# A change to a kernel

A Trainium2 kernel in raw Bass for eight cores. Each change is traced through the code before it is run; then its result is given, and at the end why.

## The inputs

From the reference program:

~~~python
D_MODEL = 1024
BATCH = 16
SEQ = 2048
DEPTH = 2
A_HEADS = 8
A_NOPE = 64
A_ROPE = 32
A_V = 64
A_Q_LORA = 256
A_KV_LORA = 128
ROPE_THETA = 10000.0
Q_BLOCK = 128
B_HEADS = 8
B_HEAD_DIM = 64
B_GROUPS = ((128, 1), (512, 4), (2048, 16))
C_HEADS = 8
C_KV_HEADS = 2
C_HEAD_DIM = 64
C_RADIUS = 128
N_BUCKETS = 32
MAX_DISTANCE = 1024
D_FF_DENSE = 2816
N_EXPERTS = 8
TOP_K = 2
D_FF_EXPERT = 3584
N_BRANCH = 3
EPS = 1e-6
NEG_INF = -1e30
A_COLS = A_Q_LORA + A_KV_LORA + A_ROPE
B_COLS = 3 * B_HEADS * B_HEAD_DIM
C_COLS = (C_HEADS + 2 * C_KV_HEADS) * C_HEAD_DIM
G_COLS = N_BRANCH * D_MODEL
IN_COLS = A_COLS + B_COLS + C_COLS + G_COLS
kernel_name = 'hybrid_gated_mla_dilated_swa_moe_encoder'
def setup_inputs(seed: int = 0) -> dict:
    key = jax.random.key(seed)
    ks = iter(jax.random.split(key, 32))
    n_dense = (DEPTH + 1) // 2
    n_moe = DEPTH // 2
    L = DEPTH
    def nrm(shape, scale):
        return jax.random.normal(next(ks), shape, jnp.float32) * scale
    def gain(shape):
        return 1.0 + nrm(shape, 0.05)
    return {
        'x': nrm((BATCH, SEQ, D_MODEL), 1.0),
        'norm1_g': gain((L, D_MODEL)),
        'w_in': nrm((L, D_MODEL, IN_COLS), D_MODEL ** -0.5),
        'q_norm_g': gain((L, A_Q_LORA)),
        'w_uq': nrm((L, A_Q_LORA, A_HEADS * (A_NOPE + A_ROPE)), A_Q_LORA ** -0.5),
        'kv_norm_g': gain((L, A_KV_LORA)),
        'w_ukv': nrm((L, A_KV_LORA, A_HEADS * (A_NOPE + A_V)), A_KV_LORA ** -0.5),
        'sink_logit': nrm((L, C_HEADS), 0.5),
        'rel_bias': nrm((N_BUCKETS, B_HEADS + C_HEADS), 0.5),
        'w_branch_a': nrm((L, A_HEADS * A_V, D_MODEL), (A_HEADS * A_V) ** -0.5),
        'w_branch_b': nrm((L, B_HEADS * B_HEAD_DIM, D_MODEL), (B_HEADS * B_HEAD_DIM) ** -0.5),
        'w_branch_c': nrm((L, C_HEADS * C_HEAD_DIM, D_MODEL), (C_HEADS * C_HEAD_DIM) ** -0.5),
        'w_out': nrm((L, D_MODEL, D_MODEL), D_MODEL ** -0.5),
        'norm2_g': gain((L, D_MODEL)),
        'ffn_w_gate': nrm((n_dense, D_MODEL, D_FF_DENSE), D_MODEL ** -0.5),
        'ffn_w_up': nrm((n_dense, D_MODEL, D_FF_DENSE), D_MODEL ** -0.5),
        'ffn_w_down': nrm((n_dense, D_FF_DENSE, D_MODEL), D_FF_DENSE ** -0.5),
        'router_w': nrm((n_moe, D_MODEL, N_EXPERTS), D_MODEL ** -0.5),
        'exp_w_gate': nrm((n_moe, N_EXPERTS, D_MODEL, D_FF_EXPERT), D_MODEL ** -0.5),
        'exp_w_up': nrm((n_moe, N_EXPERTS, D_MODEL, D_FF_EXPERT), D_MODEL ** -0.5),
        'exp_w_down': nrm((n_moe, N_EXPERTS, D_FF_EXPERT, D_MODEL), D_FF_EXPERT ** -0.5),
        'final_g': gain((D_MODEL,)),
    }
~~~

## The kernel

This version passes the check below. Parts that the changes do not touch are left out, as marked.

~~~python
import math
from contextlib import ExitStack
import numpy as np
import concourse.bass as bass
import concourse.mybir as mybir
from concourse.bass_utils import run_bass_kernel_spmd
F32 = mybir.dt.float32
BF16 = mybir.dt.bfloat16
I32 = mybir.dt.int32
AF = mybir.ActivationFunctionType
ALU = mybir.AluOpType
AX = mybir.AxisListType
S = 2048
D = 1024
KC = 8
NT = 4
TW = 512
# ... lines 18 to 20 left out
C0 = 1952
# ... lines 22 to 26 left out
GW = 2048
# ... lines 28 to 33 left out
NG = DFE // 512
# ... lines 35 to 45 left out
def _interval(ap):
# ... lines 47 to 50 left out
    lo = hi = ap.offset % ap.ap[0][0]
# ... lines 52 to 61 left out
class Prog:
# ... lines 63 to 73 left out
        self.waited = {}
# ... lines 75 to 78 left out
    def _new_sem(self, name):
        s = self.stack.enter_context(self.nc.semaphore(name))
        self.sems.append(s)
# ... lines 82 to 84 left out
        for (sp, lo, hi) in ivs:
# ... lines 86 to 137 left out
    def retire(self, groups):
        self.gen += 1
        for k in [k for k in self.state if k[0] in groups]:
            st = self.state.pop(k)
            for t in list(st[1]) + ([st[0]] if st[0] is not None else []):
                for (sp, lo, hi) in t[4]:
                    d = self.dead.setdefault(sp, {})
                    o = d.get((lo, hi, t[0]))
                    if o is None or o[1] < t[1]:
                        d[(lo, hi, t[0])] = t
    def op(self, eng, fn, reads=(), writes=(), aps=()):
# ... lines 149 to 156 left out
        self.ops[eng].append((fn, waits, self.eng_sem[eng], 1))
        self._update(tok, reads, writes)
    def dma(self, eng, fn, slot, reads=(), writes=(), aps=()):
        ivs = frozenset(v for v in map(_interval, aps) if v is not None)
        waits = self._deps(eng, reads, writes, ivs)
        slot.count += 16
        tok = (slot.sem, slot.count, eng, True, ivs)
        self.ops[eng].append((fn, waits, slot.sem, 16))
        self._update(tok, reads, writes)
    def wait_all(self, eng, keys):
        waits = self._deps(eng, keys, ())
        self.ops[eng].append((None, waits, None, 0))
    def load_flags(self, aps, key):
        for eng in ENGS:
            waits = self._deps(eng, [key], ())
            for b, ap in aps:
                self.ops[eng].append((ap, waits, "flag", b))
# ... lines 174 to 222 left out
def _const_tables():
# ... lines 224 to 235 left out
    mult = np.zeros((16, 4, 512), np.float32)
# ... lines 237 to 240 left out
    mult = mult.reshape(16, GW)
    ident = np.eye(128, dtype=np.float32)
    return rope, oh, mult, ident
def build(nseq=NSEQ, dbg=None, stop=99, do_tables=True, xp=0, flags=()):
    nc = bass.Bass("TRN2", target_bir_lowering=False)
    def din(name, shape, dt=F32):
        return nc.dram_tensor(name, list(shape), dt, kind="ExternalInput").ap()
# ... lines 248 to 275 left out
    ebf_d = [nc.dram_tensor("ebf%d" % i, [NE * NG * 128, 4096], BF16, kind="Internal").ap() for i in range(3)]
# ... lines 277 to 280 left out
    gtab_d = nc.dram_tensor("gtab", [16, GW], BF16, kind="Internal").ap()
    tabb_d = nc.dram_tensor("tabb", [128, 8 * 640], BF16, kind="Internal").ap()
    tabc_d = nc.dram_tensor("tabc", [128, 8 * 384], BF16, kind="Internal").ap()
# ... lines 284 to 287 left out
    with ExitStack() as st:
        P = Prog(nc, st)
        def sb(name, shape, dt):
            return st.enter_context(nc.sbuf_tensor(name, list(shape), dt))
        xT = sb("xT", [128, KC, S], F32)
        hT = sb("hT", [128, KC, S], BF16)
        arena = sb("arena", [128, 49152], BF16)
        wx = sb("wx", [128, 7168], BF16)
# ... lines 296 to 303 left out
        psall = st.enter_context(nc.psum_tensor("ps", [128, 4096], F32))
        ps = [psall[:, i * 512:(i + 1) * 512] for i in range(8)]
        def cv(off, n, dt=BF16):
            if dt == BF16:
                return arena[:, off:off + n]
            return arena[:, off:off + 2 * n].bitcast(F32)
        slots = {}
        def slot(name):
            if name not in slots:
                slots[name] = Slot(P, name)
            return slots[name]
        PSK = [("PS", i) for i in range(8)]
        def mm(out, lhsT, rhs, start, stop, reads, writes):
            P.op("pe", lambda e: e.matmul(out, lhsT=lhsT, rhs=rhs, start=start, stop=stop), reads, writes, (lhsT, rhs))
        def tr(out, in_, reads, writes):
            P.op("pe", lambda e: e.transpose(out, in_, ident[:]), reads, writes, (in_,))
        def act(out, in_, func, reads, writes, scale=None, bias=None, accum=None):
            kw = {}
            if accum is not None:
                kw["accum_out"] = accum
            if scale is not None:
                kw["scale"] = scale
            if bias is not None:
                kw["bias"] = bias
            P.op("act", lambda e: e.activation(out=out, in_=in_, func=func, **kw), reads, writes, (out, in_) + ((accum,) if accum is not None else ()))
        def cp(eng, out, in_, reads, writes):
            if eng == "act":
                P.op("act", lambda e: e.activation(out=out, in_=in_, func=AF.Copy), reads, writes, (out, in_))
            else:
                P.op(eng, lambda e: e.tensor_copy(out=out, in_=in_), reads, writes, (out, in_))
        def tt(out, in0, in1, op, reads, writes, eng="dve"):
            P.op(eng, lambda e: e.tensor_tensor(out=out, in0=in0, in1=in1, op=op), reads, writes, (out, in0, in1))
# ... lines 336 to 348 left out
        def memset(eng, ap, val, writes):
            P.op(eng, lambda e: e.memset(ap, val), (), writes, (ap,))
        def dma(eng, out, in_, sl, reads, writes):
            P.dma(eng, lambda e: e.dma_start(out=out, in_=in_), sl, reads, writes, (out, in_))
# ... lines 353 to 361 left out
        def precast(n):
            for _ in range(n):
                if precast_todo:
                    w, r = precast_todo.pop(0)
                    src = exp_src[w][r * 128:(r + 1) * 128, :].rearrange("p (a c) -> (p a) c", c=2048)
                    dst = ebf_d[w][r * 128:(r + 1) * 128, :].rearrange("p (a c) -> (p a) c", c=2048)
# ... lines 368 to 381 left out
        U = 24576
# ... lines 383 to 387 left out
        R = U + 15872
# ... lines 389 to 426 left out
        def tables_load(h):
            for g, (w, off, back, at) in enumerate(TBG):
                row = (h + 8 * (g == 3)) * GW + g * 512 + 256
                src = bass.AP(gtab_d.tensor, row - back, [[1, 128], [1, w]])
                dma("sp", wx[:, at:at + w], src, slot("tbw%d" % g), [("D", "gtab", j) for j in range(4)], [("T", "tbw", g)])
        def tables_head(h):
            tbb = wx[:, 4640:5280]
            tbc = wx[:, 5280:5664]
            for g, (w, off, back, at) in enumerate(TBG):
                view = wx[:, at:at + w][:, w - 1::-1]
                out = tbc if g == 3 else tbb[:, off:off + w]
                if g == 0:
                    view = view.rearrange("p (a r) -> p r a", r=4)
                    out = out.rearrange("p (r a) -> p r a", r=4)
                cp("pool", out, view, [("T", "tbw", g)], [("T", "tb", g)])
            dma("sp", tabb_d[:, h * 640:(h + 1) * 640], tbb, slot("tabb"), [("T", "tb", g) for g in range(3)], [("D", "tabb", h)])
            dma("sp", tabc_d[:, h * 384:(h + 1) * 384], tbc, slot("tabc"), [("T", "tb", 3)], [("D", "tabc", h)])
        def attention(Q, K, V, scale, h, qkeys, kkeys, vkey, ychunk0, fillers=()):
# ... lines 445 to 448 left out
            fillers = list(fillers)
            nfill = len(fillers)
            steps = [(qt, k2) for qt in range(NT) for k2 in range(8)]
            queue = []
            done = 0
            def pv_one():
                b, k2, qt = queue.pop(0)
                ob = 4 + qt % 2
                for k in range(2):
                    mm(ps[ob][:, :], V[:, 2 * k2 + k, :], Pt[b][:, k * 512:(k + 1) * 512], k2 + k == 0, k2 == 7 and k == 1,
                       [("A", "Pt", b), vkey], [PSK[ob]])
                if k2 == 7:
                    qsl = slice(qt * TW, (qt + 1) * TW)
                    recip(rd[nr, :], ps[ob][dr, :], [PSK[ob]], [("W", "rd")])
                    tt(yT[nr, chunk, qsl], ps[ob][nr, :], rd[nr, :], ALU.mult, [PSK[ob], ("W", "rd")],
                       [("Y", chunk, qt, parity)] + YX)
            for si, (qt, k2) in enumerate(steps):
                b = si % 3
                s0 = 2 * (si % 2)
                for k in range(2):
                    kb = 2 * k2 + k
# ... lines 470 to 472 left out
                if si % 8 == 4 and h < 7:
                    P.wait_all("pool", [("A", "Pt", b)])
                    precast(1)
                queue.append((b, k2, qt))
                if len(queue) > 2:
                    pv_one()
                if done < nfill and done * len(steps) < (si + 1) * nfill:
                    fillers[done]()
                    done += 1
            while queue:
                pv_one()
        def early_a(l, part=None):
            rope = arena[:, 8192:12288].bitcast(F32)
            Wq = cv(R, 2048).rearrange("p (k h c) -> p k h c", k=2, h=8)
            Wkv = cv(R + 2048, 1024)
            Wa = cv(R + 3072, 3072).rearrange("p (k c) -> p k c", k=8)
            Wkpe = cv(R + 6144, 1024).rearrange("p (k c) -> p k c", k=8)
            Wvb = arena[:, 0:4096].rearrange("p (k c) -> p k c", k=8)
            win = w_in_d[l].rearrange("(k p) c -> p k c", p=128)
            if part != 1:
                dma("pool", Wa, win[:, :, 0:384], slot("Wa"), [], [("B", "Wa")])
                dma("pool", Wkpe[:, :, 0:96], win[:, :, 320:416], slot("Wkpe"), [], [("B", "Wkpe", 0)])
                dma("pool", Wkpe[:, :, 96:112], win[:, :, 400:416], slot("Wkpe"), [], [("B", "Wkpe", 1)])
                dma("pool", Wkpe[:, :, 112:128], win[:, :, 384:400], slot("Wkpe"), [], [("B", "Wkpe", 2)])
            if part != 0:
                dma("sp", rope, c_rope_d, slot("rope"), [], [("Y", "rope")])
                dma("pool", Wvb, win[:, :, B0 + 1024:B0 + 1536], slot("Wvb"), [], [("Y", "Wvb")])
                wuq = w_uq_d[l].rearrange("(k p) (h c) -> p k h c", p=128, h=8)
                for kc in range(2):
                    dma("pool", Wq[:, kc, :, 0:96], wuq[:, kc, :, :], slot("Wq%d" % kc), [], [("B", "Wq", 3 * kc + 0)])
# ... lines 503 to 509 stand in the diff
            sqA = arena[:, 18432:19968].rearrange("p (c t) -> p c t", c=3)
            sdA = arena[:, 19968:22016].bitcast(F32).rearrange("p (c t) -> p c t", c=2)
            kt1 = arena[:, 22016:23040].bitcast(F32)
            kt2 = arena[:, 23040:24064].bitcast(F32)
            Wq = cv(R, 2048).rearrange("p (k h c) -> p k h c", k=2, h=8)
            Wkv = cv(R + 2048, 1024)
            Wa = cv(R + 3072, 3072).rearrange("p (k c) -> p k c", k=8)
            Wkpe = cv(R + 6144, 1024).rearrange("p (k c) -> p k c", k=8)
            Wvb = arena[:, 0:4096].rearrange("p (k c) -> p k c", k=8)
            vst = [arena[:, 4096 + i * 768:4864 + i * 768] for i in range(2)]
            memset("pool", Vb[0][:, :, 64:128], 1.0, [("A", "V", 0)])
            memset("pool", Vb[1][:, :, 0:64], 1.0, [("A", "V", 1)])
            for i in range(2):
                memset("pool", vst[i].rearrange("p (q c) -> p q c", q=4)[:, :, 64:128], 1.0, [("Y", "vst1", i)])
            for t in range(NT):
                tsl = slice(t * TW, (t + 1) * TW)
                hk = [("H", kc, t) for kc in range(KC)]
                for c in range(3):
                    for kc in range(KC):
                        mm(ps[c][:, :], Wa[:, kc, c * 128:(c + 1) * 128], hT[:, kc, tsl], kc == 0, kc == KC - 1,
                           [("B", "Wa"), hk[kc]], [PSK[c]])
                for kc in range(KC):
                    mm(ps[3][:, :], Wkpe[:, kc, :], hT[:, kc, tsl], kc == 0, kc == KC - 1, [("B", "Wkpe", 0), ("B", "Wkpe", 1), ("B", "Wkpe", 2), hk[kc]], [PSK[3]])
                for c in range(3):
                    act(sqA[:, c, :], ps[c][:, :], AF.Square, [PSK[c]], [("Y", "sqA", c)])
# ... lines 535 to 561 left out
            def proj_chunks(h):
                hb = h % 2
                voff = 64 if hb else 0
                chunks = []
                def mk_t(t):
                    def f():
                        tsl = slice(t * TW, (t + 1) * TW)
                        for kc in range(2):
                            mm(ps[6][:, :], Wq[:, kc, h, :], qnT[:, kc, tsl], kc == 0, kc == 1,
                               [("B", "Wq", x) for x in range(3 * kc, 3 * kc + 3)] + [("Y", "qnT", kc, t)], [PSK[6]])
                        tt(Qb[hb][:, tsl], ps[6][:, :], rope[:, tsl], ALU.mult, [PSK[6], ("Y", "rope")], [("A", "Q", hb, t)])
                        mm(ps[7][0:64, :], Wkv[:, h * 128:h * 128 + 64], kvnT[:, tsl], True, True,
                           [("B", "Wkv"), ("Y", "kvnT", t)], [PSK[7]])
                        cp(EVAC, Kb[hb][0:64, tsl], ps[7][0:64, :], [PSK[7]], [("A", "K", hb, t)])
                    return f
                def mk_v(half):
                    def f():
                        bank = 6 + half
                        pv = ps[bank][:, :].rearrange("p (b c) -> p b c", b=8)
                        for j in range(8):
                            tb = half * 8 + j
                            mm(pv[:, j, :], kvnT[:, tb * 128:(tb + 1) * 128], Wkv[:, h * 128 + 64:h * 128 + 128], True, True,
                               [("B", "Wkv"), ("Y", "kvnT", tb // 4)], [PSK[bank]])
                        cp(EVAC, Vb[hb][:, half * 8:half * 8 + 8, voff:voff + 64], pv, [PSK[bank]], [("A", "V", hb)])
                    return f
                for t in range(NT):
                    chunks.append(mk_t(t))
                for half in range(2):
                    chunks.append(mk_v(half))
                return chunks
            for c in proj_chunks(0):
                c()
            if first:
# ... lines 595 to 608 stand in the diff
            tabs = [cv(20736 + i * 1280, 1280).rearrange("p (h c) -> p h c", h=2) for i in range(2)]
# ... lines 610 to 618 stand in the diff
                for w in range(2):
# ... lines 620 to 650 stand in the diff
                        units.append(mk(w, t))
                return units
# ... lines 653 to 661 stand in the diff
                    pv = []
# ... lines 663 to 669 stand in the diff
                        qk = []
                        pv = []
                        for k in range(2):
                            j = 2 * j2 + k
                            lo = max(0, 128 * j - 64)
                            hi = min(512, 128 * j + 192)
# ... lines 676 to 682 stand in the diff
                    pv = []
                    for k in range(2):
                        kb = 2 * k2 + k
                        a0 = 32 * kb - 16
                        lo = max(0, a0)
                        hi = min(512, a0 + 64)
                        qv = bass.AP(Q.tensor, Q[rows, 64 + a0:64 + a0 + 1].offset, [list(Q[rows, 0:1].ap[0]), [512, 4], [1, 64]])
# ... lines 690 to 696 stand in the diff
                nr = slice(64 * (h % 2), 64 * (h % 2) + 64)
                dr = slice(64 - 64 * (h % 2), 128 - 64 * (h % 2))
                chunk = 4 + h // 2
                for r in range(4):
                    rd_ = rdb[r % 2]
                    act(rd_[nr, :], ps[r][dr, :], AF.Ln, [PSK[r]], [("W", "rdb", r % 2)])
                    act(rd_[nr, :], rd_[nr, :], AF.Exp, [("W", "rdb", r % 2)], [("W", "rdb", r % 2)], scale=-1.0)
                    tt(yT[nr, chunk, r::4], ps[r][nr, :], rd_[nr, :], ALU.mult, [PSK[r], ("W", "rdb", r % 2)],
                       [("Y", chunk, r, h % 2)])
            queue = []
            def pv_one():
                h, b, pv, last = queue.pop(0)
                i = (h // 2) % 2
                for n_, (o, v, r, oc, pc, first) in enumerate(pv):
                    mm(ps[r][:, oc], v, Pb[b][:, pc], first, last and n_ >= len(pv) - 4,
# ... lines 712 to 723 stand in the diff
                    units = proj_units(h // 2 + 1)
                steps = head_steps(h)
# ... lines 726 to 732 stand in the diff
                    n += 1
                    for (oc, kk, qq) in qk:
                        mm(ps[sbk][:, oc], kk, qq, True, True, qkk, [PSK[sbk]])
                    act(Pb[b], ps[sbk][:, :], AF.Exp, [PSK[sbk]], [("A", "Pb", b)], scale=0.125)
                    pvw = Pb[b].rearrange("p (n c) -> p n c", n=nb)
                    tt(pvw, pvw, tab, ALU.mult, [("A", "Pb", b), ("Y", "tabs", i)], [("A", "Pb", b)])
                    queue.append((h, b, pv, si == len(steps) - 1))
# ... lines 740 to 766 stand in the diff
                    dma("pool", Wq[q % 2][:, :, w * 64:(w + 1) * 64], win[:, :, c0:c0 + 64], slot("Wcq%d_%d" % (q % 2, w)), [], [("A", "Wcq", q % 2, w)])
            def proj_q(q):
                i = q % 2
                def mk(t):
                    def f():
                        for kc in range(KC):
                            mm(ps[7][:, :], Wq[i][:, kc, :], hT[:, kc, t * TW:(t + 1) * TW], kc == 0, kc == KC - 1,
                               [("A", "Wcq", i, 0), ("A", "Wcq", i, 1), ("H", kc, t)], [PSK[7]])
                        cp("dve", Qc[i][:, 128 + t * TW:128 + (t + 1) * TW], ps[7][:, :], [PSK[7]], [("A", "Q", i, t)])
                    return f
# ... lines 777 to 787 stand in the diff
                        mm(ps[bank][:, j * 128:(j + 1) * 128], hT[:, kc, tb * 128:(tb + 1) * 128], Wkv[:, kc, 128:256], kc == 0, kc == KC - 1,
# ... lines 789 to 800 stand in the diff
                di = slice(64 - 64 * (h // 4), 128 - 64 * (h // 4))
                chunk = 8 + h // 2
                col = l * 8 + h
                rd_ = rdc[n % 2]
                rk = ("A", "rdc", n % 2)
                act(rd_[ni, :], ps[bank][di, :], AF.Ln, [PSK[bank], ("C", "esink")], [rk], bias=esink[di, col:col + 1])
                act(rd_[ni, :], rd_[ni, :], AF.Exp, [rk], [rk], scale=-1.0)
                tt(yT[nr, chunk, t * TW:(t + 1) * TW], ps[bank][ni, :], rd_[ni, :], ALU.mult, [PSK[bank], rk], [("Y", chunk, t, h % 2)])
            queue = []
            fin = [0]
            def pv_one():
                hi_, h, w, b, k2 = queue.pop(0)
                for k in range(2):
                    kb = 2 * k2 + k
                    segs = []
                    for qb in range(max(0, kb - 1), min(16, kb + 2)):
                        if segs and segs[-1][0] // 4 == qb // 4 and (qb <= kb or kb == 0):
                            segs[-1][1] = qb + 1
                        else:
                            segs.append([qb, qb + 1])
                    for (s0, s1) in segs:
                        st_ = kb == 0 or (kb % 4 == 3 and s0 == kb + 1)
                        bank = (hi_ * 4 + s0 // 4) % 3
                        c0 = (s0 % 4) * 128
                        p0 = k * 384 + (s0 - kb + 1) * 128
                        n_ = (s1 - s0) * 128
                        mm(ps[bank][:, c0:c0 + n_], Vc[:, kb, w * 64:w * 64 + 128], Pc[b][:, p0:p0 + n_], st_, kb == 15 or (kb % 4 == 0 and kb > 0 and s1 == kb),
                           [("A", "Pc", b), ("A", "V", kb // 4), ("A", "ones")], [PSK[bank]])
                    if kb % 4 == 0 and kb > 0 or kb == 15:
# ... lines 830 to 866 stand in the diff
            Wg = [wx[:, i * 2048:(i + 1) * 2048].rearrange("p (k c) -> p k c", k=8) for i in range(2)]
            Wbr = [wx[:, 4096 + i * 1024:4096 + (i + 1) * 1024].rearrange("p (k c) -> p k c", k=4) for i in range(2)]
            gsb = [wx[:, 6144 + i * 512:6144 + (i + 1) * 512] for i in range(2)]
            win = w_in_d[l].rearrange("(k p) c -> p k c", p=128)
            n = 0
            m = 0
            for cp in range(4):
                for b in range(3):
                    wi = n % 2
                    n += 1
                    col = G0 + b * 1024 + cp * 256
                    dma("pool", Wg[wi], win[:, :, col:col + 256], slot("Wg%d" % wi), [], [("W", "Wg", wi)])
                    wbr = w_br_d[b][l].rearrange("(k p) c -> p k c", p=128)
                    dma("pool", Wbr[wi], wbr[:, :, cp * 256:(cp + 1) * 256], slot("Wbr%d" % wi), [], [("W", "Wbr", wi)])
                    precast(1)
                    for cc in range(2):
                        c = 2 * cp + cc
                        csl = slice(cc * 128, (cc + 1) * 128)
                        for t in range(NT):
                            tsl = slice(t * TW, (t + 1) * TW)
# ... lines 887 to 889 left out
                            pb = ps[2 + gb]
                            for kc in range(KC):
                                mm(pg[:, :], Wg[wi][:, kc, csl], hT[:, kc, tsl], kc == 0, kc == KC - 1,
# ... lines 893 to 1061 left out
        def park(s, t, stage):
# ... lines 1063 to 1091 left out
            if stage == 0:
                for j in range(4):
# ... lines 1094 to 1097 left out
                    for half in range(2):
                        bank = (2 * tb + half) % 4
                        pv = ps[bank][:, :].rearrange("p (k c) -> p k c", k=4)
# ... lines 1101 to 1158 left out
        def moe_blocks():
# ... lines 1160 to 1165 left out
            hb = hT[:].rearrange("p k s -> p (k s)")
# ... lines 1167 to 1178 left out
            B = 45056
# ... lines 1180 to 1223 left out
            def load_w(c):
                T, w = divmod(c, 2)
# ... lines 1226 to 1249 left out
            def transp(b):
                hi = b % 2
                for kc2 in range(4):
                    bank = 4 + kc2
                    pv = ps[bank][:, :].bitcast(BF16).rearrange("p (k c) -> p k c", k=2)
# ... lines 1255 to 1272 left out
            for b in range(NBLK):
                hi = b % 2
# ... lines 1275 to 1277 left out
                for g in range(NG):
                    T = b * NG + g
# ... lines 1280 to 1305 left out
                for tb in range(4):
# ... lines 1307 to 1319 left out
                    act(fss[xi], fss[xi], AF.Sqrt, [("M", "fss", xi), ("C", "cst")], [("M", "fss", xi)], scale=1.0 / D, bias=cst[:, 0:1])
                    recip(fss[xi], fss[xi], [("M", "fss", xi)], [("M", "fss", xi)])
                    stt(xrow[xi], osb[oi], fss[xi], gbc, ALU.mult, ALU.mult, ok + [("M", "fss", xi), ("M", "gbc")], [("M", "xrow", xi)])
# ... lines 1323 to 1326 left out
                if b >= NMIN - 1:
                    P.wait_all("sp", [("D", w, b, tb) for w in ("out", "xr") for tb in range(4)] + [("M", "WR", i) for i in range(7)]
                               + [("M", "hg", j) for j in range(4)] + [("M", "ent", i) for i in range(3)])
        def chain(gcol, base):
            waiting = []
            def post(t):
                if waiting:
                    norm_b(waiting.pop(), gcol, base, 2 + (t + 1) % 2)
                norm_a(t, gcol, base)
                waiting.append(t)
                if t == NT - 1:
                    norm_b(waiting.pop(), gcol, base, 2 + t % 2)
            return post
        for t in range(NT):
            load_xT(0, t, ("sp", "act"))
        early_a(0)
        first_norm = chain(0, TOP if False else 33792)
        for t in range(NT):
            first_norm(t)
# ... lines 1346 to 1359 stand in the diff
                    P.emit()
                    return nc
                gate_phase(l)
                if l == 0:
                    late = [out_norm(l, l * 16 + 8)]
                    P.retire(("G", "W", "Y"))
                    ffn_groups(ffn_wg_d[0], ffn_wu_d[0], ffn_wd_d[0], DFF, [0], late, chain(16, 33792))
                    fence()
                else:
                    out_park(l, s)
                    fence()
        moe_blocks()
        P.emit()
    return nc
class KeyList(tuple):
    pass
def _flat(keys):
    out = []
    for k in keys:
        if isinstance(k, KeyList):
            out.extend(k)
        else:
            out.append(k)
    return out
def _host_consts(inp):
    rope, oh, mult, ident = _const_tables()
# ... lines 1386 to 1435 left out
~~~

## The check

Each version is built for the chip and then run in the instruction-level simulator with its race detector on. The run must end, and the outputs must be finite and agree with the reference within bounds. A version can fail by a data race, a semaphore race, a deadlock, NaN or inf, wrong values, a read of memory that it has not written, or a refusal by the build. The simulator fills memory that was never written with NaN and refuses most reads of bytes that still belong to an earlier tile. The race detector takes semaphore waits and drains, with what follows from them, as order. Queue order serves between TensorE's matmuls and transposes, except in the row-tile case below; on another engine it does not order a compute instruction's write after an earlier compute instruction's read, whatever the distance. It also counts as data races, when nothing orders them, two engines on one PSUM bank and 32-partition quadrant, reads included; two matmuls from different row tiles of one tiling mode into one bank and quadrant; and two Pool instructions in which different Q7 cores both read or both write the same 16 partitions, the cores being counted from each operand's start partition. A wait on an engine's compute instruction covers its earlier compute instructions. Most reads of SBUF or PSUM bytes last written under another tensor's name are refused, padding included.

## Change 1, to the kernel above

~~~diff
--- before.py
+++ after.py
@@ -503,7 +503,7 @@
                     dma("pool", Wq[:, kc, :, 96:112], wuq[:, kc, :, 80:96], slot("Wq%d" % kc), [], [("B", "Wq", 3 * kc + 1)])
                     dma("pool", Wq[:, kc, :, 112:128], wuq[:, kc, :, 64:80], slot("Wq%d" % kc), [], [("B", "Wq", 3 * kc + 2)])
                 dma("pool", Wkv, w_ukv_d[l], slot("Wkv"), [], [("B", "Wkv")])
-        def mixer_a(l, first):
+        def mixer_a(l, first, ahead):
             rope = arena[:, 8192:12288].bitcast(F32)
             qnT = arena[:, 12288:16384].rearrange("p (c s) -> p c s", c=2)
             kvnT = arena[:, 16384:18432]
@@ -595,14 +595,17 @@
                 tables_first()
             for h in range(8):
                 hb = h % 2
+                extra = []
+                if h == 7:
+                    P.retire(("Y", "B", "T", "W"))
+                    extra = ahead()
                 if first:
                     tables_load(h)
                 attention(Qb[hb], Kb[hb], Vb[hb], 96.0 ** -0.5, h,
                           [("A", "Q", hb, t) for t in range(NT)],
                           [KeyList([("A", "K", hb, t), ("A", "Kpe", hb, t, 0), ("A", "Kpe", hb, t, 1)]) for t in range(NT)],
-                          ("A", "V", hb), 0, fillers=(proj_chunks(h + 1) if h + 1 < 8 else []) + ([lambda h=h: tables_head(h)] if first else []))
+                          ("A", "V", hb), 0, fillers=(proj_chunks(h + 1) if h + 1 < 8 else extra) + ([lambda h=h: tables_head(h)] if first else []))
         def mixer_b(l):
-            Vp = [cv(U + i * 9216, 9216).rearrange("p (o b c) -> p o b c", o=3, b=16) for i in range(2)]
             Kp = [cv(U + 18432 + i * 2048, 2048) for i in range(2)]
             Pb = [cv(U + 22528 + i * 512, 512) for i in range(4)]
             Qp = [cv(16384 + i * 2176, 2176) for i in range(2)]
@@ -610,9 +613,6 @@
             Wqk = [wx[:, i * 5120:i * 5120 + 2048].rearrange("p (k c) -> p k c", k=8) for i in range(2)]
             rdb = [wx[:, 2048 + i * 1024:3072 + i * 1024].bitcast(F32) for i in range(2)]
             win = w_in_d[l].rearrange("(k p) c -> p k c", p=128)
-            for i in range(2):
-                memset("pool", Qp[i][:, 0:64], 0.0, [("A", "Qz", i)])
-                memset("pool", Qp[i][:, 2112:2176], 0.0, [("A", "Qz", i)])
             vbk = [("D", "vb", tb) for tb in range(16)]
             def load_pair(pp):
                 i = pp % 2
@@ -620,31 +620,37 @@
                     c0 = B0 + w * 512 + pp * 128
                     dma("pool", Wqk[i][:, :, w * 128:(w + 1) * 128], win[:, :, c0:c0 + 128], slot("Wqk%d_%d" % (i, w)), [], [("W", "Wqk", i, w)])
                 dma("sp", tabs[i].rearrange("p h c -> p (h c)"), tabb_d[:, pp * 1280:(pp + 1) * 1280], slot("tabl%d" % i), [("D", "tabb", 2 * pp), ("D", "tabb", 2 * pp + 1)], [("Y", "tabs", i)])
-            def load_v(pp):
+            def vpos(pp, o, blk):
+                if pp == 0 and o == 2:
+                    return 12288 + blk * 192
+                if pp == 0 and o == 1:
+                    return 40448 + blk * 192 if blk < 12 else 23296 + (blk - 12) * 192
+                return U + (pp % 2) * 9216 + o * 3072 + blk * 192
+            def load_v(pp, os_):
                 i = pp % 2
-                for r in range(4):
-                    for o in range(3):
+                for o in os_:
+                    for r in range(4):
                         if o == 0:
                             src = bass.AP(vb_d.tensor, r * 512 * 768 + pp * 192, [[768, 128], [128 * 768, 4], [1, 192]])
                         elif o == 1:
                             src = bass.AP(vb_d.tensor, r * 768 + pp * 192, [[4 * 768, 128], [512 * 768, 4], [1, 192]])
                         else:
                             src = bass.AP(vb_d.tensor, r * 768 + pp * 192, [[16 * 768, 128], [4 * 768, 4], [1, 192]])
-                        dma("sp", Vp[i][:, o, r * 4:r * 4 + 4, :], src, slot("Vp%d_%d_%d" % (i, o, r)), vbk, [("A", "Vp", i, o, r)])
-            def proj_units(pp):
+                        dma("sp", cv(vpos(pp, o, 4 * r), 768).rearrange("p (b c) -> p b c", b=4), src, slot("Vp%d_%d_%d" % (i, o, r)), vbk, [("A", "Vp", i, o, r)])
+            def proj_units(pp, pb=(7, 7)):
                 i = pp % 2
                 units = []
                 def mk(w, t):
                     def f():
                         tsl = slice(t * TW, (t + 1) * TW)
                         for kc in range(KC):
-                            mm(ps[7][:, :], Wqk[i][:, kc, w * 128:(w + 1) * 128], hT[:, kc, tsl], kc == 0, kc == KC - 1,
-                               [("W", "Wqk", i, w), ("H", kc, t)], [PSK[7]])
+                            mm(ps[pb[w]][:, :], Wqk[i][:, kc, w * 128:(w + 1) * 128], hT[:, kc, tsl], kc == 0, kc == KC - 1,
+                               [("W", "Wqk", i, w), ("H", kc, t)], [PSK[pb[w]]])
                         if w == 0:
                             dst = Qp[i][:, 64:2112].rearrange("p (r a) -> p r a", r=4)[:, :, t * 128:(t + 1) * 128]
-                            cp("dve", dst, ps[7].rearrange("p (a r) -> p r a", r=4), [PSK[7]], [("A", "Q", i, t)])
+                            cp("dve", dst, ps[pb[w]].rearrange("p (a r) -> p r a", r=4), [PSK[pb[w]]], [("A", "bQ", i, t)])
                         else:
-                            cp("dve", Kp[i][:, tsl], ps[7], [PSK[7]], [("A", "K", i, t)])
+                            cp("dve", Kp[i][:, tsl], ps[pb[w]], [PSK[pb[w]]], [("A", "bK", i, t)])
                     return f
                 for t in range(NT):
                     for w in range(2):
@@ -653,9 +659,11 @@
             def head_steps(h):
                 i = (h // 2) % 2
                 rows = slice(64 * (h % 2), 64 * (h % 2) + 64)
-                vc = slice(64 * (h % 2), 64 * (h % 2) + 128)
+                def V(o, blk):
+                    at = vpos(h // 2, o, blk) + 64 * (h % 2)
+                    return arena[:, at:at + 128]
                 tab = tabs[i][:, h % 2, :]
-                Q, K, V = Qp[i], Kp[i], Vp[i]
+                Q, K = Qp[i], Kp[i]
                 steps = []
                 for r in range(4):
                     qk = []
@@ -663,7 +671,7 @@
                     for m in range(4):
                         c0 = r * 512 + m
                         qk.append((slice(m * 128, m * 128 + 128), K[rows, r + 4 * m:r + 4 * m + 2033:16], Q[rows, 64 + c0:64 + c0 + 509:4]))
-                        pv.append((2, V[:, 2, r * 4 + m, vc], r, slice(m, m + 509, 4), slice(m * 128, m * 128 + 128), m == 0))
+                        pv.append((2, V(2, r * 4 + m), r, slice(m, m + 509, 4), slice(m * 128, m * 128 + 128), m == 0))
                     steps.append((qk, tab[:, 512:640].unsqueeze(1).broadcast_to([128, 4, 128]), 4, pv))
                 for r in range(4):
                     for j2 in range(2):
@@ -676,7 +684,7 @@
                             p0 = k * 256 - (128 * j - 64)
                             q0 = 64 + r * 512 + 128 * j - 64
                             qk.append((slice(k * 256, k * 256 + 256), K[rows, 512 * j + r:512 * j + r + 509:4], Q[rows, q0:q0 + 256]))
-                            pv.append((1, V[:, 1, r * 4 + j, vc], r, slice(lo, hi), slice(p0 + lo, p0 + hi), False))
+                            pv.append((1, V(1, r * 4 + j), r, slice(lo, hi), slice(p0 + lo, p0 + hi), False))
                         steps.append((qk, tab[:, 256:512].unsqueeze(1).broadcast_to([128, 2, 256]), 2, pv))
                 for k2 in range(8):
                     qk = []
@@ -690,7 +698,7 @@
                         qk.append((slice(k * 256, k * 256 + 256), K[rows, kb * 128:(kb + 1) * 128], qv))
                         for r in range(4):
                             p0 = k * 256 + r * 64 - a0
-                            pv.append((0, V[:, 0, kb, vc], r, slice(lo, hi), slice(p0 + lo, p0 + hi), False))
+                            pv.append((0, V(0, kb), r, slice(lo, hi), slice(p0 + lo, p0 + hi), False))
                     steps.append((qk, tab[:, 0:256].unsqueeze(1).broadcast_to([128, 2, 256]), 2, pv))
                 return steps
             def finalize(h):
@@ -712,12 +720,22 @@
                        [("A", "Pb", b)] + [("A", "Vp", i, o, x) for x in range(4)], [PSK[r]])
                 if last:
                     finalize(h)
-            load_pair(0)
-            load_v(0)
-            for f in proj_units(0):
-                f()
-            n = 0
-            for h in range(8):
+            def pre():
+                load_pair(0)
+                for i in range(2):
+                    memset("pool", Qp[i][:, 0:64], 0.0, [("A", "bQz", i)])
+                    memset("pool", Qp[i][:, 2112:2176], 0.0, [("A", "bQz", i)])
+                load_v(0, (2, 1))
+                return proj_units(0, (6, 7))
+            def main(ahead):
+                load_v(0, (0,))
+                n = 0
+                units = []
+                for h in range(8):
+                    n, units = head(h, n, units, ahead)
+                while queue:
+                    pv_one()
+            def head(h, n, units, ahead):
                 i = (h // 2) % 2
                 if h % 2 == 0 and h < 6:
                     load_pair(h // 2 + 1)
@@ -726,7 +744,7 @@
                 mine = units[:4] if h % 2 == 0 else units[4:]
                 if h >= 6:
                     mine = []
-                qkk = [("A", "Q", i, t) for t in range(NT)] + [("A", "K", i, t) for t in range(NT)] + [("A", "Qz", i)]
+                qkk = [("A", "bQ", i, t) for t in range(NT)] + [("A", "bK", i, t) for t in range(NT)] + [("A", "bQz", i)]
                 for si, (qk, tab, nb, pv) in enumerate(steps):
                     b = n % 4
                     sbk = 4 + n % 3
@@ -740,27 +758,27 @@
                     if len(queue) > 3:
                         pv_one()
                     if si == 4 and h % 2 == 0 and h < 6:
-                        load_v(h // 2 + 1)
+                        load_v(h // 2 + 1, (2, 1, 0))
+                    if h == 6 and si == 4:
+                        P.retire(("A", "Y", "W"))
+                        units = ahead()
+                    if h >= 6 and units and si in (7, 9, 11, 13, 15, 17, 19) + ((1, 3, 5) if h == 7 else ()):
+                        units.pop(0)()
                     if mine and si in (2, 4, 9, 14):
                         mine.pop(0)()
-            while queue:
-                pv_one()
+                return n, units
+            return pre, main
         def mixer_c(l):
             Vc = cv(U, 3072).rearrange("p (b c) -> p b c", b=16)
             Kc = cv(U + 3072, 2048)
-            Qc = [cv(U + 5120 + i * 2304, 2304) for i in range(2)]
+            Qc = [cv(U + 5120 + i * 15360, 2304) for i in range(2)]
             Pc = [cv(U + 9728 + i * 768, 768) for i in range(4)]
-            tabs = cv(U + 12800, 3072).rearrange("p (h c) -> p h c", h=8)
+            heads = [q + 4 * w for q in range(4) for w in range(2)]
+            tabs = {h: cv(U + (7424 if n < 4 else 12800) + (n % 4) * 384, 384) for n, h in enumerate(heads)}
             rdc = [cv(U + 15872 + i * 1024, 512, F32) for i in range(2)]
-            Wkv = cv(U + 17920, 2048).rearrange("p (k c) -> p k c", k=8)
-            Wq = [cv(U + 19968 + i * 1024, 1024).rearrange("p (k c) -> p k c", k=8) for i in range(2)]
+            Wkv = cv(U + 18432, 2048).rearrange("p (k c) -> p k c", k=8)
+            Wq = [wx[:, i * 1024:(i + 1) * 1024].rearrange("p (k c) -> p k c", k=8) for i in range(2)]
             win = w_in_d[l].rearrange("(k p) c -> p k c", p=128)
-            memset("pool", Vc[:, :, 64:128], 1.0, [("A", "ones")])
-            for i in range(2):
-                memset("pool", Qc[i][:, 0:128], 0.0, [("A", "Qz", i)])
-                memset("pool", Qc[i][:, 2176:2304], 0.0, [("A", "Qz", i)])
-            dma("act", cv(U + 12800, 3072), tabc_d, slot("tabl"), [("D", "tabc", h) for h in range(8)], [("A", "tabs")])
-            dma("pool", Wkv, win[:, :, C0 + 512:C0 + 768], slot("Wkvc"), [], [("A", "Wkvc")])
             def load_q(q):
                 for w in range(2):
                     c0 = C0 + (q + 4 * w) * 64
@@ -777,11 +795,11 @@
                 return [mk(t) for t in range(NT)]
             def mk_k(t):
                 for kc in range(KC):
-                    mm(ps[6][:, :], Wkv[:, kc, 0:128], hT[:, kc, t * TW:(t + 1) * TW], kc == 0, kc == KC - 1,
-                       [("A", "Wkvc"), ("H", kc, t)], [PSK[6]])
-                cp("act", Kc[:, t * TW:(t + 1) * TW], ps[6][:, :], [PSK[6]], [("A", "K", t)])
+                    mm(ps[7][:, :], Wkv[:, kc, 0:128], hT[:, kc, t * TW:(t + 1) * TW], kc == 0, kc == KC - 1,
+                       [("A", "Wkvc"), ("H", kc, t)], [PSK[7]])
+                cp("act", Kc[:, t * TW:(t + 1) * TW], ps[7][:, :], [PSK[7]], [("A", "K", t)])
             def mk_v(b4):
-                bank = 4 + b4 % 2
+                bank = 7
                 for j in range(4):
                     tb = 4 * b4 + j
                     for kc in range(KC):
@@ -789,12 +807,24 @@
                            [("A", "Wkvc"), ("H", kc, b4)], [PSK[bank]])
                 cp("act", Vc[:, b4 * 4:b4 * 4 + 4, :].rearrange("p b (x c) -> p b x c", x=3)[:, :, 0::2, :],
                    ps[bank].rearrange("p (b w c) -> p b w c", b=4, w=2), [PSK[bank]], [("A", "V", b4)])
-            load_q(0)
-            q0 = proj_q(0)
-            for t in range(NT):
-                mk_k(t)
-                q0[t]()
-                mk_v(t)
+            def load_tabs(ns):
+                for n in ns:
+                    h = heads[n]
+                    dma("sp", tabs[h], tabc_d[:, h * 384:(h + 1) * 384], slot("tabl%d" % n), [("D", "tabc", h)], [("A", "tabs", h)])
+            def pads(i):
+                memset("pool", Qc[i][:, 0:128], 0.0, [("A", "cQz", i)])
+                memset("pool", Qc[i][:, 2176:2304], 0.0, [("A", "cQz", i)])
+            def pre():
+                dma("pool", Wkv, win[:, :, C0 + 512:C0 + 768], slot("Wkvc"), [], [("A", "Wkvc")])
+                load_q(0)
+                load_tabs(range(4))
+                memset("pool", Vc[:, :, 64:128], 1.0, [("A", "ones")])
+                pads(0)
+                q0 = proj_q(0)
+                units = []
+                for t in range(NT):
+                    units += [lambda t=t: mk_k(t), q0[t], lambda t=t: mk_v(t)]
+                return units
             def finalize(h, t, bank, n):
                 nr = slice(64 * (h % 2), 64 * (h % 2) + 64)
                 ni = slice(64 * (h // 4), 64 * (h // 4) + 64)
@@ -830,37 +860,41 @@
                         t = (kb - 1) // 4
                         finalize(h, t, (hi_ * 4 + t) % 3, fin[0])
                         fin[0] += 1
-            n = 0
-            hi_ = 0
-            for q in range(4):
-                i = q % 2
-                units = []
-                if q < 3:
-                    load_q(q + 1)
-                    units = proj_q(q + 1)
-                for w in range(2):
-                    h = q + 4 * w
-                    rows = slice(64 * w, 64 * w + 64)
-                    for k2 in range(8):
-                        b = n % 4
-                        sbk = 3 + 2 * (n % 2)
-                        n += 1
-                        for k in range(2):
-                            kb = 2 * k2 + k
-                            mm(ps[sbk + k][:, 0:384], Kc[rows, kb * 128:(kb + 1) * 128], Qc[i][rows, kb * 128:kb * 128 + 384], True, True,
-                               [("A", "K", kb // 4), ("A", "Qz", i)] + [("A", "Q", i, t) for t in range(NT)], [PSK[sbk + k]])
-                        sv = psall[:, sbk * 512:(sbk + 2) * 512].rearrange("p (k c) -> p k c", k=2)[:, :, 0:384]
-                        pvw = Pc[b].rearrange("p (k c) -> p k c", k=2)
-                        act(pvw, sv, AF.Exp, [PSK[sbk], PSK[sbk + 1]], [("A", "Pc", b)], scale=0.125)
-                        tt(pvw, pvw, tabs[:, h, :].unsqueeze(1).broadcast_to([128, 2, 384]), ALU.mult, [("A", "Pc", b), ("A", "tabs")], [("A", "Pc", b)])
-                        queue.append((hi_, h, w, b, k2))
-                        if len(queue) > 2:
-                            pv_one()
-                        if k2 in (3, 7) and units:
-                            units.pop(0)()
-                    hi_ += 1
-            while queue:
-                pv_one()
+            def main():
+                load_tabs(range(4, 8))
+                pads(1)
+                n = 0
+                hi_ = 0
+                for q in range(4):
+                    i = q % 2
+                    units = []
+                    if q < 3:
+                        load_q(q + 1)
+                        units = proj_q(q + 1)
+                    for w in range(2):
+                        h = q + 4 * w
+                        rows = slice(64 * w, 64 * w + 64)
+                        for k2 in range(8):
+                            b = n % 4
+                            sbk = 3 + 2 * (n % 2)
+                            n += 1
+                            for k in range(2):
+                                kb = 2 * k2 + k
+                                mm(ps[sbk + k][:, 0:384], Kc[rows, kb * 128:(kb + 1) * 128], Qc[i][rows, kb * 128:kb * 128 + 384], True, True,
+                                   [("A", "K", kb // 4), ("A", "cQz", i)] + [("A", "Q", i, t) for t in range(NT)], [PSK[sbk + k]])
+                            sv = psall[:, sbk * 512:(sbk + 2) * 512].rearrange("p (k c) -> p k c", k=2)[:, :, 0:384]
+                            pvw = Pc[b].rearrange("p (k c) -> p k c", k=2)
+                            act(pvw, sv, AF.Exp, [PSK[sbk], PSK[sbk + 1]], [("A", "Pc", b)], scale=0.125)
+                            tt(pvw, pvw, tabs[h].unsqueeze(1).broadcast_to([128, 2, 384]), ALU.mult, [("A", "Pc", b), ("A", "tabs", h)], [("A", "Pc", b)])
+                            queue.append((hi_, h, w, b, k2))
+                            if len(queue) > 2:
+                                pv_one()
+                            if k2 in (3, 7) and units:
+                                units.pop(0)()
+                        hi_ += 1
+                while queue:
+                    pv_one()
+            return pre, main
         def gate_phase(l):
             merged = cv(U, 16384).rearrange("p (c s) -> p c s", c=8)
             mtemp = cv(U + 16384, 4096, F32).rearrange("p (c s) -> p c s", c=2)
@@ -1346,14 +1380,17 @@
         fence()
         for s in range(nseq):
             for l in range(NL):
-                mixer_a(l, s == 0 and l == 0)
+                b_pre, b_main = mixer_b(l)
+                c_pre, c_main = mixer_c(l)
+                mixer_a(l, s == 0 and l == 0, b_pre)
                 fence()
                 P.retire(("W", "T"))
-                mixer_b(l)
+                b_main(c_pre)
                 fence()
                 P.retire(("W",))
-                mixer_c(l)
+                c_main()
                 fence()
+                P.retire(("W",))
                 if dbg == ("y", s, l):
                     dma("sp", dbg_d, arena[:, 0:24576], slot("dbg"), [("Y", "dump")], [("D", "dbg")])
                     P.wait_all("sp", [("D", "dbg")])
~~~

### Trace

1. Hunks in order.
 - `mixer_a` takes `ahead`. At h == 7 it retires Y, B, T and W, calls `ahead()`, and uses the result as fillers.
 - `mixer_b` loses `Vp` and its eager `memset` pair.
 - `vpos` gives V addresses in `arena`. `load_v` takes a list of o, and `proj_units` takes banks.
 - Q/K/pad keys are renamed `bQ`, `bK`, `bQz`.
 - `head_steps` reads V through `vpos`.
 - The body splits into `pre`, `main` and `head`. At h 6, si 4 it retires A, Y and W and calls C's `pre`.
 - `mixer_c` moves Qc[1], the tables, `Wkv` and `Wq` (to `wx`), sends K and V projections to bank 7, and splits into `pre` and `main`.
 - The driver builds both mixers first and adds a `retire(("W",))`.

2. Arena map. `U = 24576` and `R = U + 15872` = 40448. yT chunks are 2048 columns each: A 0..8192, B 8192..16384, C 16384..24576. In mixer A, `qnT` is 12288..16384, `kvnT` 16384..18432, `Wq` 40448..42496, `Wkv` 42496..43520, `Wa` 43520..46592 and `Wkpe` up to 47616.

3. Does retiring live keys lose an order? `retire` moves the writer and all readers of each key into `self.dead` by interval. `op` and `dma` pass intervals of their operands to `_deps`, and the code loops `for (sp, lo, hi) in ivs`. The loop body is left out. If it adds overlapping dead tokens, as `retire` implies, a read of `Pb[b]` after the retire at h 6 still meets the `tt` token that wrote it. PSUM order rests on the PS keys, which are never retired. Nothing printed contradicts this.

4. B's `pre` during A head 7. `proj_chunks(7)` was issued as fillers of head 6, so `qnT`, `kvnT`, `rope`, `Wq` and `Wkv` have no later reader. The new writes are:
 - Wqk[0] at wx 0..2048;
 - tabs[0] at 20736..22016;
 - Qp[0] 16384..18560 and Qp[1] 18560..20736;
 - Kp[0] 43008..45056;
 - o = 2 of pair 0 at 12288..15360;
 - o = 1 of pair 0 at 40448..42752 for blocks 0..11, and 23296..24064 for blocks 12..15.

 Head 7 of A uses its Q, K, V and Pt below R, and yT chunk 3. The printed ranges are disjoint. The positions of `rd` and of the TBG buffers in `wx` are left out. Projection banks (6, 7) are the banks of the former A fillers; PV uses 4 and 5. The fillers' copies carry PS keys.

5. Does o = 2 at 12288 collide with B's output? That range is yT chunk 6, which head 4 writes first. Its `tt` waits on PSK[r], which head 4's matmuls wrote after those of heads 0 and 1. The Trainium skill's TensorE page says matmuls complete in program order, so that wait also covers the old V reads. Chunk 4 (8192..10240) does not touch it. This one is ordered.

6. Does o = 1 of pair 0 collide with another V load? The general formula is `return U + (pp % 2) * 9216 + o * 3072 + blk * 192`. For pp = 1, o = 2:
 - base 24576 + 9216 + 6144 = 39936;
 - r = 0: 39936..40704;
 - r = 1: 40704..41472;
 - r = 2: 41472..42240;
 - r = 3: 42240..43008.

 For pp = 0, o = 1, `return 40448 + blk * 192 if blk < 12`:
 - r = 0: 40448..41216;
 - r = 1: 41216..41984;
 - r = 2: 41984..42752.

 All twelve blocks of pair 0 lie inside the o = 2 region of pair 1. The next question is whether their lifetimes overlap.

7. Lifetimes. In `head`, `if si == 4 and h % 2 == 0 and h < 6: load_v(h // 2 + 1, (2, 1, 0))`. At h = 0 this issues `load_v(1, ...)`, with o = 2 as its first group. Steps 0..3 of a head use o = 2, steps 4..11 use o = 1, steps 12..19 use o = 0. At si = 4 the queue has grown to 4 before `pv_one` pops one, so only the PV of steps 0 and 1 has been issued. No o = 1 PV of head 0 has been issued. Head 1 (h // 2 = 0) reads the same twelve blocks again at its steps 4..11, through `V(1, r * 4 + j)`.

8. Is there a wait between them? The DMA writes `("A", "Vp", 1, 2, r)` and reads `vbk`. The matmul reads `("A", "Vp", i, o, x)` for x in 0..3, with i = 0 and o = 1. These keys differ. The interval test works against `dead`, and no retire runs from the start of B's `main` until h 6, so neither pair 0's live reads nor pair 1's new write is in it. The SP DMA therefore does not wait for the PE's o = 1 reads, and those PE reads carry no wait on slot `Vp1_2_r`. The fence before `b_main` precedes both. The old layout put o = 1 of pair 0 at U + 3072 = 27648, clear of 33792..43008, so keys alone sufficed there; the move removed that separation.

9. Could an indirect order arise? Pair 1's loads are first consumed at head 2, which waits for the DMA, but that comes after the reads of heads 0 and 1. `load_pair(1)` waits and `mine` fillers concern `wx`, `tabs`, `Qp` and `Kp`, not these slots. The `tt` of step 4 on `tabs` says nothing about `Vp1_2_r`. Nothing printed orders the DMA with head 1's o = 1 matmuls.

10. Consequence in values. If the DMA lands early, heads 0 and 1 multiply dilated probabilities by pair 1's V rows at shifted block positions. That is finite but wrong. The unordered write against the PE reads is what the race detector sees.

11. The later pairs. Pair 2 (i = 0) loads at h = 2 into 24576..33792, which pair 0's o = 0 used and heads 0 and 1 have left; keys i = 0 order it. Pair 3 loads at h = 4 into i = 1, ordered by key. The 23296 blocks lie after tabs[1], which ends at 23296, and before 24576, so that piece is clean.

12. C's `pre` at h 6, where pair 3 is live at 33792..43008 and Kp[1] at 45056..47104. Its ranges are Vc 24576..27648, Kc 27648..29696, Qc[0] 29696..32000, four tables 32000..33536 and `Wkv` 43008..45056. These occupy i = 0 areas whose readers are retired. Wq[0] at wx 0..1024 is old Wqk[0]. Bank 7 is idle, since `mine` is empty for h >= 6 and scores use 4..6. Units: 12 in all, 7 popped in head 6 and 5 in head 7.

13. C's `main`: Qc[1] is at 45056..47360, tables 4..7 at 37376..38912, Pc 34304..37376 and rdc 40448..42496. These are disjoint and come after a fence.

14. Weighing. The collision of steps 6 to 8 holds on every schedule: SP DMA writes to 40448..42752 have no order with PE reads in heads 0 and 1 of mixer B, in the first layer. Wrong values could accompany it, but the race is the more certain finding. The left-out body of `_deps` could only save it by comparing live keys by address, and the printed use of `dead` gives no sign of that. The forecast is a data race.

Verdict before the run: it fails with a data race (chance of passing: 4 in 100).

### Result

The version failed with a data race.

~~~text
RaceCondition: Single-core race (core 0)
READ(arena) without proper synchronization with prior op WRITE(arena) that updates s_Vp1_2_0 to 16, but this READ only waited on s_Vp1_2_0 >= 0. The prior op is SDMA packets on HWDGE queue of SP (qSPDynamicHW) engines 0,1,2,3,4,5,6,7,8,9,10,11,12,13,14,15 (#102 on engine 0).
Prior Instruction I-79481 :  SP DMACopy out=[dt.bfloat16@arena_set+39936:[[49152, 128], [192, 4], [1, 192]]] in=[dt.bfloat16@vb_set+192:[[3072, 512], [1, 1], [1, 192]]] queue=qSPDynamicHW mode=Copy oob_is_err=True cce_op=AluOpType.bypass single_packet=False ant_dge_precooked=False  update:S[s_Vp1_2_0]+=16
Current Instruction I-2156 :  PE Matmult out=[dt.float32@ps_set:[[4096, 128], [1, 192]]] in=[dt.bfloat16@arena_set+47168:[[49152, 128], [1, 192]], dt.bfloat16@arena_set+40448:[[49152, 128], [1, 128]]] start_tensor_calc=False stop_tensor_calc=False tile_size=(128, 128) tile_position=(0, 0)  update:S[e_pe]++1
~~~

## Trying a fix

Steps 6 to 8 found it: the SP write at 39936 on `s_Vp1_2_0` meets PE's read at 40448. The load needs later issue and pair 0's o = 1 keys; moving needs free space. Separately, C's `tabl1` reuses pair 3's semaphore before head 6's wait.

~~~diff
--- before.py
+++ after.py
@@ -637,5 +637,6 @@
                         else:
                             src = bass.AP(vb_d.tensor, r * 768 + pp * 192, [[16 * 768, 128], [4 * 768, 4], [1, 192]])
-                        dma("sp", cv(vpos(pp, o, 4 * r), 768).rearrange("p (b c) -> p b c", b=4), src, slot("Vp%d_%d_%d" % (i, o, r)), vbk, [("A", "Vp", i, o, r)])
+                        dma("sp", cv(vpos(pp, o, 4 * r), 768).rearrange("p (b c) -> p b c", b=4), src, slot("Vp%d_%d_%d" % (i, o, r)), vbk,
+                            [("A", "Vp", i, o, r)] + ([("A", "Vp", 0, 1, r)] if pp == 1 and o == 2 else []))
             def proj_units(pp, pb=(7, 7)):
                 i = pp % 2
@@ -759,5 +760,7 @@
                         pv_one()
                     if si == 4 and h % 2 == 0 and h < 6:
-                        load_v(h // 2 + 1, (2, 1, 0))
+                        load_v(h // 2 + 1, (2, 1, 0) if h else (1, 0))
+                    if h == 1 and si == 14:
+                        load_v(1, (2,))
                     if h == 6 and si == 4:
                         P.retire(("A", "Y", "W"))
@@ -811,5 +814,5 @@
                 for n in ns:
                     h = heads[n]
-                    dma("sp", tabs[h], tabc_d[:, h * 384:(h + 1) * 384], slot("tabl%d" % n), [("D", "tabc", h)], [("A", "tabs", h)])
+                    dma("sp", tabs[h], tabc_d[:, h * 384:(h + 1) * 384], slot("tabl%d" % (n + 2)), [("D", "tabc", h)], [("A", "tabs", h)])
             def pads(i):
                 memset("pool", Qc[i][:, 0:128], 0.0, [("A", "cQz", i)])
~~~

At head 1, si 14, `pv_one` has issued step 11, the last o = 1 read. Each such matmul reads all four o = 1 keys, so writing key r orders each load after them all. Head 2 waits through its own key. Pair 2's o = 1 load waits on the shared key, without a cycle. Slots `tabl2` to `tabl9` part C from B and add two semaphores. Left-out placements and later races remain the main risk. Chance of passing: 80 in 100.

The patched version failed with a data race.

~~~text
RaceCondition: Single-core race (core 0)
READ(arena) without proper synchronization with prior op WRITE(arena) which is Pool instruction #97, but this READ is only synchronized with Pool instructions through #86.
Prior Instruction I-74845 :  PL Memset out=[dt.bfloat16@arena_set+29696:[[49152, 128], [1, 128]]] mode=Const constant=0  update:S[e_pool]++1
Current Instruction I-4002 :  PE Matmult out=[dt.float32@ps_set+1536:[[4096, 128], [1, 384]]] in=[dt.bfloat16@arena_set+29696:[[49152, 64], [1, 384]], dt.bfloat16@arena_set+27648:[[49152, 64], [1, 128]]] start_tensor_calc=True stop_tensor_calc=True tile_size=(64, 128) tile_position=(0, 0)  update:S[e_pe]++1
~~~

### A second try, on top of the first

The `s_Vp1_2_0` fault is gone; another one shows. Pool #97 is `pads(0)`'s left-pad memset at 29696, and PE's is C main's first score matmul, columns 29696 to 30080. PE is synchronized with Pool only through #86. Both pad memsets write ("A","cQz",0). A key holds one writer, `st[0]`, and `retire` files only its `t[4]`, so a retirement after both keeps only the right pad, 31872 to 32000. Likely `fence()` causes that loss, or credits a wait it lacks; its body is left out. The split of `mixer_c` put the memsets before the fence. B's `pre` has the same pattern. The repair here orders PE after both memsets while the key is live. `wait_all` in each `pre` does so: waiting on Pool's later memset covers its earlier ones.

~~~diff
--- before.py
+++ after.py
@@ -727,4 +727,5 @@
                     memset("pool", Qp[i][:, 0:64], 0.0, [("A", "bQz", i)])
                     memset("pool", Qp[i][:, 2112:2176], 0.0, [("A", "bQz", i)])
+                P.wait_all("pe", [("A", "bQz", i) for i in range(2)])
                 load_v(0, (2, 1))
                 return proj_units(0, (6, 7))
@@ -824,4 +825,5 @@
                 memset("pool", Vc[:, :, 64:128], 1.0, [("A", "ones")])
                 pads(0)
+                P.wait_all("pe", [("A", "cQz", 0)])
                 q0 = proj_q(0)
                 units = []
~~~

Each wait is placed after its memsets and before the fence, so PE is ordered behind both pads whatever later happens to the keys. The memsets depend only on earlier operations, so no cycle should form, and no space or semaphore is added. The remaining risk is another key whose earlier writer or reader was dropped before a retirement, in later mixers or in layer 1. Chance of passing: 72 in 100.

The patched version passed the check.

The first run shows the V race gone. The second shows the pad race gone, though not how its order was lost: `fence()` and `_update` are left out, so "Likely `fence()` causes that loss" stays a guess, and "keeps only the right pad" rests on lines not printed. The patched version was not run on a chip. The patch cures both faults. It gives up prefetching pair 1's o = 2 from head 0 and holds PE in each `pre`. No run tested the `tabl` slots or B's wait alone. In the code C's `tabl1` load stands after head 6's first wait, not before it; the risk was that nothing printed orders SP's load after that wait or after pair 3's increment. A separate key for each pad memset was another place to mend.

## Why change 1 failed

Live state is matched by key, retired state by address; that rule comes from the code and the first message. Before the change, separate V regions kept two unrelated keys safe.

A chip can be harmed. Nothing holds SP's load of pair 1's V behind PE's o = 1 reads, so head 0 or 1 can multiply by pair 1's V.

The second fault has its own rule: a key that several instructions write, when it is retired before a later reader has waited, must keep every write that the reader needs. The code shows one slot for a writer, `st[0]`, so, unless the left-out `_update` keeps it elsewhere, a write that a later one replaces there is no longer filed by its own address when the key is retired. That this loss happened here is likely, not shown. Before the change the memsets stood in `mixer_c` after the fence, with their key still live. A wait placed directly after them rests on neither the retirement nor the fence.

The trace in hindsight. The forecast was right for the first run. Steps 6 to 8 decided it, and they hold. The message settles step 14's doubt about `_deps`: the read had no wait on that slot.

Step 5 is false in one place. "That range is yT chunk 6": 12288..15360 is chunk 6 up to 14336, then the first 1024 columns of chunk 7, which heads 6 and 7 write. The ordering argument still holds there.

Step 3 rested on the left-out body of `_deps`, and did not ask what `st[0]` keeps when one key has two writers. Step 4's "Q, K, V and Pt below R" rested on left-out layout lines. Step 10's wrong values were not run.

Steps 12 and 13 compared the ranges of C's buffers but did not follow Qc[0]'s pads from `pre` across the fence to PE's first read. The run of the first try showed that second race; the patched version passed.

To carry over. When a buffer is moved into space that another buffer's later load also covers, and live dependencies go by key, compare address ranges over the lifetimes of both, including prefetches issued while the first is still being read. When a write is moved ahead of a fence or a retirement, check that its order with the later reader survives, above all where one key has several writers.
